# A change to a kernel

A Trainium2 kernel in raw Bass. Each change is traced through the code before it is run; then its result is given, and at the end why.

## The inputs

From the reference program:

~~~python
D_MODEL = 1024
BATCH = 1
SEQ = 1024
DEPTH = 2
EPS = 1e-6
Q_BLOCK = 128
HEAD_DIM = 64
MIX_WIDTH = D_MODEL
A_V = 2 * HEAD_DIM
A_WIDTH = MIX_WIDTH // 2
A_HEADS = A_WIDTH // A_V
B_WINDOWS = (2, 4, 8, 16)
B_GROUPS = len(B_WINDOWS)
B_WIDTH = MIX_WIDTH - A_WIDTH
B_GROUP_DIM = B_WIDTH // B_GROUPS
EVEN_IN = 2 * (2 * A_HEADS * HEAD_DIM) + A_WIDTH + B_WIDTH
C_WIDTH = MIX_WIDTH // 2
CONV_W = 3
D_WIDTH = MIX_WIDTH - C_WIDTH
D_HEADS = D_WIDTH // HEAD_DIM
D_BRANCHES = ((128, 1), (512, 4), (2048, 16))
ODD_IN = 3 * C_WIDTH + 3 * D_WIDTH
D_FF = -(-8 * D_MODEL // (3 * 256)) * 256
N_EVEN = (DEPTH + 1) // 2
N_ODD = DEPTH // 2
kernel_name = "hybrid_diffattn_pool_shortconv_dilated"
_drawn_inputs = setup_inputs
def setup_inputs(seed: int = 0) -> dict:
    key = jax.random.key(seed)
    ks = jax.random.split(key, 24)
    f32 = jnp.float32
    def nrm(k, shape, scale):
        return jax.random.normal(k, shape, f32) * scale
    return {
        "x": nrm(ks[0], (BATCH, SEQ, D_MODEL), 1.0),
        "norm_mix": 1.0 + nrm(ks[1], (DEPTH, D_MODEL), 0.05),
        "norm_ffn": 1.0 + nrm(ks[2], (DEPTH, D_MODEL), 0.05),
        "ev_w_in": nrm(ks[3], (N_EVEN, D_MODEL, EVEN_IN), D_MODEL ** -0.5),
        "ev_w_out": nrm(ks[4], (N_EVEN, MIX_WIDTH, D_MODEL), MIX_WIDTH ** -0.5),
        "ev_q_gain": 1.0 + nrm(ks[5], (N_EVEN, HEAD_DIM), 0.05),
        "ev_k_gain": 1.0 + nrm(ks[6], (N_EVEN, HEAD_DIM), 0.05),
        "ev_lambda_q1": nrm(ks[7], (N_EVEN, HEAD_DIM), 0.1),
        "ev_lambda_k1": nrm(ks[8], (N_EVEN, HEAD_DIM), 0.1),
        "ev_lambda_q2": nrm(ks[9], (N_EVEN, HEAD_DIM), 0.1),
        "ev_lambda_k2": nrm(ks[10], (N_EVEN, HEAD_DIM), 0.1),
        "ev_subln_gain": 1.0 + nrm(ks[11], (N_EVEN, A_V), 0.05),
        "ev_pool_w": nrm(ks[12], (N_EVEN, B_GROUPS, B_GROUP_DIM, B_GROUP_DIM), B_GROUP_DIM ** -0.5),
        "ev_pool_scale": 1.0 + nrm(ks[13], (N_EVEN, B_WIDTH), 0.1),
        "od_w_in": nrm(ks[14], (N_ODD, D_MODEL, ODD_IN), D_MODEL ** -0.5),
        "od_w_out": nrm(ks[15], (N_ODD, MIX_WIDTH, D_MODEL), MIX_WIDTH ** -0.5),
        "od_conv_w": nrm(ks[16], (N_ODD, CONV_W, C_WIDTH), CONV_W ** -0.5),
        "od_q_gain": 1.0 + nrm(ks[17], (N_ODD, HEAD_DIM), 0.05),
        "od_k_gain": 1.0 + nrm(ks[18], (N_ODD, HEAD_DIM), 0.05),
        "ffn_w_gate": nrm(ks[19], (DEPTH, D_MODEL, D_FF), D_MODEL ** -0.5),
        "ffn_w_up": nrm(ks[20], (DEPTH, D_MODEL, D_FF), D_MODEL ** -0.5),
        "ffn_w_down": nrm(ks[21], (DEPTH, D_FF, D_MODEL), D_FF ** -0.5),
    }
def setup_inputs(seed=0):
    import zlib
    import numpy as np
    out = dict(_drawn_inputs(seed))
    spreads = {}
    factors = {'ev_lambda_k1': 170.816,
     'ev_lambda_q2': 6.904,
     'ev_lambda_k2': 8.0,
     'od_q_gain': 8.0,
     'od_k_gain': 8.0,
     'ev_lambda_q1': 64.0}
    for name, (base, spread) in spreads.items():
        noise = np.random.default_rng([zlib.crc32(name.encode()), seed]).standard_normal(out[name].shape)
        drawn = base * np.exp(spread * noise) if base else spread * noise
        out[name] = __import__('jax').numpy.asarray(drawn.astype(out[name].dtype))
    for name, factor in factors.items():
        out[name] = (out[name] * factor).astype(out[name].dtype)
    return out
~~~

## The kernel

This version passes the check below. Parts that the changes do not touch are left out, as marked.

~~~python
from contextlib import ExitStack
import numpy as np
import concourse.bass as bass
from concourse import mybir
F32 = mybir.dt.float32
F32R = mybir.dt.float32r
BF16 = mybir.dt.bfloat16
ALU = mybir.AluOpType
ACT = mybir.ActivationFunctionType
AX_X = mybir.AxisListType.X
P = 128
TOK = 1024
D = 1024
NT = TOK // P
KC = D // P
HALF = 512
# ... lines 17 to 21 left out
HD = 64
UNITS = 4
# ... lines 24 to 42 left out
class Tally:
    def __init__(self, eng, sem):
        self.eng, self.sem, self.n, self.reg = eng, sem, 0, 0
    def did(self, ins):
        ins.then_inc(self.sem, 1)
        self.n += 1
    def wait(self):
        self.eng.wait_ge(self.sem, self.reg + self.n if not isinstance(self.reg, int) else self.n)
    def link(self, ins):
        self.did(ins)
        self.wait()
def trunk(nc, a, out):
    ctx = ExitStack()
    with ctx:
# ... lines 57 to 62 left out
        KB = 1024
# ... lines 64 to 68 left out
        HH = at("HH", [P, KC, TOK], F32R, oHH)
        HL = at("HL", [P, KC, TOK], F32R, oHL)
# ... lines 71 to 74 left out
        Y = at("Y", [P, NT, HALF], F32, oA)
# ... lines 76 to 81 left out
        WVl = at("WVl", [P, KC, HALF], F32R, oC + 16 * KB)
        QK = at("QK", [P, 2 * UNITS, TOK], F32, oC)
        V = at("V", [P, NT, HALF], F32, oV)
        RG = at("RG", [P, 2, KC, P], F32, oRG)
        SQ = [at(f"SQ{b}", [P, HALF], F32, oRG + 2 * KB * b) for b in range(2)]
        QN = [at(f"QN{b}", [P, HALF], F32, oRG + 4 * KB + 2 * KB * b) for b in range(2)]
        QST = [at(f"QST{m}", [P, TOK], F32R, oRG + 4 * KB * m) for m in range(2)]
        RD = at("RD", [P, 2, D], F32, oRD)
        RV = at("RV", [P, 4, HALF], F32, oRD)
        RQ = [at(f"RQ{b}", [P, 2, HALF], F32, oRD + 4 * KB * b) for b in range(2)]
        T0 = at("T0", [P, TOK], F32, oT)
        T1 = at("T1", [P, TOK], F32, oT + 4 * KB)
        DIST = at("DIST", [P, TOK], F32, oT)
        MASK = at("MASK", [P, TOK], F32, oT + 4 * KB)
# ... lines 96 to 98 left out
        IDN = at("IDN", [P, P], F32, oK + 6 * KB)
# ... lines 100 to 104 left out
        K1 = [[at(f"K1{b}{m}", [P, TOK], F32R, oHH + 16 * KB * b + 4 * KB * m) for m in range(2)] for b in range(2)]
        K2 = [[at(f"K2{b}{m}", [P, TOK], F32R, oHH + 16 * KB * b + 8 * KB + 4 * KB * m) for m in range(2)] for b in range(2)]
        BIAS = [at(f"BIAS{m}", [P, TOK], F32, oHL + 4 * KB * m) for m in range(2)]
        PT = [at(f"PT{m}", [P, TOK], F32, oHL + 8 * KB + 4 * KB * m) for m in range(2)]
        PR = [[at(f"PR{m}{b}", [P, TOK], F32, oHL + 16 * KB + 8 * KB * m + 4 * KB * b) for b in range(2)] for m in range(2)]
        YSQ = at("YSQ", [P, NT, HALF], F32, oHH)
        SM = small("SM", 16 + 64)
# ... lines 112 to 121 left out
        DEN = small("DEN", 4)
        RDN = small("RDN", 4)
        SCB = small("SCB", 2)
        YSS = small("YSS", 32)
        YRS = small("YRS", 32)
        LM = small("LM", 6)
        LV = at("LV", [P, 4, HD], F32, oB)
        LJ = at("LJ", [P, HD], F32, oB + 2 * KB)
        assert base + so[0] <= nc.sbuf_top, (base + so[0], nc.sbuf_top)
        PS = ctx.enter_context(nc.psum_tensor("PS", [P, 8 * HALF], F32))
        def bank(b, n=1):
            return PS[:, b * HALF:(b + n) * HALF]
        def sem(name):
            return ctx.enter_context(nc.semaphore(name))
# ... lines 136 to 155 left out
        ja_free = [sems("ja_free0", 2), sems("ja_free1", 3)]
# ... lines 157 to 165 left out
        s_mx = [sems("s_mxA"), sems("s_mxB")]
        s_ex = [sems("s_exA"), sems("s_exB")]
        c_ok = sem("c_ok")
        t_pe = [sems("t_peA"), sems("t_peB")]
        t_ea = [sems("t_eaA"), sems("t_eaB")]
        t_ed = [sems("t_edA"), sems("t_edB")]
        o_pe = [sems("o_peA"), sems("o_peB")]
        o_ok = [sems("o_okA"), sems("o_okB")]
# ... lines 174 to 196 left out
        STACKS = 6
        STACK = [(K1, 0, 0, TOK), (K1, 1, 0, TOK)] + [(QST, m, c0, c1) for c0, c1 in ((0, 256), (256, TOK)) for m in range(2)]
        def halves(m):
            rows = (slice(0, HD), slice(HD, P))
            return rows[m], rows[1 - m]
        def stack(step, b, u):
            into, m, c0, c1 = STACK[step]
            own, other = halves(m)
# ... lines 205 to 210 stand in the diff
            elif n % 2 == 1:
                eng.wait_ge(od_add[n // 2], 4 + 3 * OUT_BANKS + 2 * t + 2)
            else:
                eng.wait_ge(fd_add[n // 2 - 1], 4 + (FG - 1) * OUT_BANKS + 2 * t + 2)
        block = ctx.enter_context(nc.Block())
        @block.sync
        def _(sp):
            def gain(n):
# ... lines 219 to 224 left out
            for L in range(2):
                wi = w_in[L][0].rearrange("(k p) n -> p k n", p=P)
                for h in range(2):
# ... lines 228 to 231 left out
                    sp.dma_start(RV[:], wi[:, 4 * h:4 * h + 4, V_COL[L]:V_COL[L] + HALF]).then_inc(wv_raw[L], 16)
# ... lines 233 to 239 left out
                for s in range(2):
                    for q in range(4):
# ... lines 242 to 244 left out
                        col = QK_COL[L] + HALF * s
                        sp.dma_start(RQ[r % 2][:], wi[:, 2 * q:2 * q + 2, col:col + HALF]).then_inc(wq_raw[L][r % 2], 16)
                sp.wait_ge(uc_done, 4) if L == 0 else sp.wait_ge(ja_free[1][2], 1 + 4)
                sp.dma_start(DIST[:], a["tables"][0]).then_inc(tab_in, 16)
                sp.dma_start(MASK[:], a["tables"][1 + L]).then_inc(tab_in, 16)
# ... lines 250 to 254 left out
                for u in range(UNITS):
# ... lines 256 to 265 left out
                sp.wait_ge(s_pe[1][L], 8 * UNITS)
# ... lines 267 to 269 left out
                def load_gu(c):
                    sp.dma_start(RG[:, 0], wgv[:, :, bass.ds(c * P, P)]).then_inc(gu_raw[L], 16)
                    sp.dma_start(RG[:, 1], wuv[:, :, bass.ds(c * P, P)]).then_inc(gu_raw[L], 16)
# ... lines 273 to 275 left out
                def load_wd(g):
                    sp.wait_ge(wd_lo[L], g)
                    sp.dma_start(RD[:], wdv[bass.ds(g, 1)].rearrange("o p r n -> p (o r) n")).then_inc(wd_raw[L], 16)
# ... lines 279 to 309 left out
        def _(pool):
            nc.gpsimd.memset(IDN[:], 0.0).then_inc(idn_ok, 1)
            nc.gpsimd.memset(EXPO[:], -0.5).then_inc(idn_ok, 1)
            pool.wait_ge(idn_ok, 2)
            nc.gpsimd.affine_select(out=IDN[:], in_=IDN[:], compare_op=ALU.not_equal, fill=1.0, base=0,
# ... lines 315 to 319 left out
            for L in range(2):
# ... lines 321 to 326 left out
                with pool.Fori(0, 2) as it:
                    for b in range(2):
                        for k in range(STACKS):
                            n = STACKS * (5 * L + 2 * it + b + 1) + k
                            src, hi, lo = stack(k, 1 - b, 2 if b else 2 * it + 1)
                            pool.wait_ge(stack_hi, n + 1)
                            pool.wait_ge(stack_lo, n)
                            nc.gpsimd.tensor_tensor(lo, src, hi.bitcast(F32), ALU.subtract).then_inc(stack_lo, 1)
# ... lines 335 to 339 left out
        def _(pe):
            def mm3(dst, lh, ll, rh, rl, first, last):
                pe.matmul(dst, lh, rh, start=first, stop=False)
                pe.matmul(dst, lh, rl, start=False, stop=False)
                return pe.matmul(dst, ll, rh, start=False, stop=last)
            def columns(wh, wl, b0):
                for n in range(2):
                    for k in range(KC):
                        ts = slice(HALF * n, HALF * n + HALF)
                        last = mm3(bank(b0 + n), wh[:, k, :], wl[:, k, :], HH[:, k, ts], HL[:, k, ts], k == 0, k == KC - 1)
                return last
            def norm_transpose(n, t):
# ... lines 352 to 354 left out
                src = (T0, T1)[t % 2]
                for k in range(KC):
                    last = pe.transpose(PS[:, 1024 * (t % 2) + P * k:1024 * (t % 2) + P * k + P], src[:, P * k:P * k + P], IDN[:])
                last.then_inc(tp_done, 1)
            def value_tile(L, t):
# ... lines 360 to 362 left out
                for k in range(KC):
# ... lines 364 to 367 left out
                    last = mm3(bank(4 + t % 4), HH[:, k, ts], HL[:, k, ts], WVh[:, at_k, :], WVl[:, at_k, :], k == 0, k == KC - 1)
                last.then_inc(v_pe, 1)
            def down_tile(lh, ll, ck, wh, wl, t, n0, done, added):
                ts = slice(P * t, P * t + P)
                for n in range(2):
                    pe.wait_ge(added, n0 + 2 * t + n + 1)
                    cs = slice(HALF * n, HALF * n + HALF)
                    for r in range(2):
                        last = mm3(bank(4 + n + 2 * (t % 2)), lh[:, ck + r, ts], ll[:, ck + r, ts], wh[:, r, cs], wl[:, r, cs],
                                   r == 0, r == 1)
                    last.then_inc(done, 1)
            def score(L, m, b, g, i):
                pe.wait_ge(s_mx[m][L], g + i + 1)
                keys = P * (i + 1)
                for c0 in range(0, keys, HALF):
                    c1 = min(keys, c0 + HALF)
                    q, dst = QST[m][:, P * i:P * i + P], PS[:, 1024 * m + c0:1024 * m + c1]
# ... lines 385 to 412 stand in the diff
                pe.sem_inc(bank_free[L], NT)
            pe.wait_ge(idn_ok, 3)
            for L in range(2):
                if L == 0:
                    for t in range(NT + 2):
                        if t < NT:
                            norm_transpose(0, t)
# ... lines 420 to 438 left out
                with pe.Fori(0, 2) as i:
                    for j in range(per):
                        pe.wait_ge(ja_lo[L], per * i + j + 1)
                        pe.wait_ge(ja_free[L][j % pairs], per // pairs * i + j // pairs + 1)
                        s = j % 2
                        columns(WGh[0][:, s], WGl[0][:, s], 2 * (j % pairs)).then_inc(ja_pe[L], 1)
                for p in range(pairs):
                    pe.wait_ge(ja_free[L][p], 1 + 2 * per // pairs)
                with pe.Fori(0, 2) as s:
                    def qk_turn(t):
                        pe.wait_ge(qk_n, 2 * NT * L + NT * s + t + 1)
                        for j in range(4):
                            last = pe.transpose(bank(t)[:, P * j:P * j + P], QN[t % 2][:, P * j:P * j + P], IDN[:])
                        last.then_inc(qk_tp, 1)
                    for q in range(4):
                        pe.wait_ge(wq_lo, 8 * L + 4 * s + q + 1)
                        for t in range(NT):
# ... lines 456 to 458 left out
                            for r in range(2):
                                last = mm3(bank(t), HH[:, 2 * q + r, ts], HL[:, 2 * q + r, ts], WQh[q % 2][:, r, :], WQl[q % 2][:, r, :],
                                           q == 0 and r == 0, q == 3 and r == 1)
                            if q == 3:
                                last.then_inc(qk_pe, 1)
                                if t >= 4:
                                    qk_turn(t - 4)
                        if q < 3:
                            last.then_inc(wq_pe[L], 1)
                    for t in range(4, NT):
                        qk_turn(t)
                pe.wait_ge(bank_free[L], 8 + 2 * NT)
                with pe.Fori(0, 2) as it:
                    for b in range(2):
                        u = 2 * it + b
                        g, h = 16 * it + 8 * b, 8 * it + 4 * b
                        stacks = STACKS * (5 * L + 2 * it + b)
                        pe.wait_ge(staged[b], 64 * (2 * L + it) + 64)
# ... lines 477 to 501 stand in the diff
                    pe.wait_ge(uc_done, 4)
                    pe.wait_ge(s_mx[1][0], 1 + 8 * UNITS)
                    for c in range(4):
                        for n in range(2):
                            if c >= 2:
                                pe.wait_ge(uh_lo[0], c - 1)
                            pe.matmul(bank(2 * (c % 2) + n), PW[:, c, :], U[:, c, HALF * n:HALF * n + HALF],
                                      start=True, stop=True).then_inc(mx_pe, 1)
                def turn_y(j):
                    if L == 0:
# ... lines 512 to 519 stand in the diff
                        last = pe.transpose(PS[:, 1024 * (j % 2) + P * t:1024 * (j % 2) + P * t + P], Y[:, t, P * j:P * j + P], IDN[:])
                    last.then_inc(yt_pe, 1)
                if L == 1:
                    for j in range(4):
# ... lines 524 to 530 stand in the diff
                    if g == 2:
                        pe.wait_ge(yt_lo, 4 * L + 4)
                    n = 2 * L + 1
                    if g == 3:
                        pe.wait_ge(yt_lo, 4 * L + 4)
                    for t in range(NT):
                        down_tile(HH, HL, 2 * pair, WDh, WDl, t, g * OUT_BANKS, od_pe[L], od_add[L])
                        if L == 0 and g == 0 and t % 2 == 1:
# ... lines 539 to 569 left out
        def _(act):
            act.dma_start(SM[:], a["small"]).then_inc(const_in, 16)
            act.dma_start(COLS[:], a["columns"]).then_inc(const_in, 16)
            for j, nm in enumerate(("ev_lambda_q1", "ev_lambda_k1", "ev_lambda_q2", "ev_lambda_k2")):
                act.dma_start(LV[:, j, :], a[nm].broadcast_to([P, HD])).then_inc(lam_in, 16)
            def copy(dst, src, **kw):
                return nc.scalar.activation(dst, src, ACT.Copy, **kw)
# ... lines 577 to 581 left out
            def norm_hi(n, t):
                act.wait_ge(tp_done, NT * n + t + 1)
                src = PS[:, 1024 * (t % 2):1024 * (t % 2) + 1024].rearrange("p (k c) -> p k c", c=P)
                copy(HH[:, :, P * t:P * t + P], src).then_inc(hh_done, 1)
            def value_out(L, t):
                act.wait_ge(v_pe, NT * L + t + 1)
                copy(V[:, t, :], bank(4 + t % 4)).then_inc(v_out, 1)
            def split_v(L, h):
# ... lines 590 to 592 left out
                ks = slice(4 - 4 * h, 8 - 4 * h)
                copy(WVh[:, ks, :], RV[:]).then_inc(wv_hi, 1)
            def split_job(L, j):
# ... lines 596 to 600 left out
                copy(WGh[0][:, j % 2], RG[:, j % 2]).then_inc(ja_hi[L], 1)
            def split_qk(L, r):
# ... lines 603 to 609 left out
                copy(WQh[r % 2][:], RQ[r % 2][:]).then_inc(wq_hi, 1)
            for L in range(2):
# ... lines 612 to 614 left out
                for t in range(NT + 3):
# ... lines 616 to 621 left out
                    if L == 0 and t == 2:
                        act.wait_ge(lam_sum, 2)
                        nc.scalar.activation(LM[:, 2:4], LM[:, 0:2], ACT.Exp).then_inc(lam_exp, 1)
# ... lines 625 to 633 left out
                for j in range(jobs):
                    act.wait_ge(ja_pe[L], j + 1)
                    if L == 0:
                        if j > 0:
                            act.wait_ge(uc_done, j)
                        copy(T0[:], PS[:, 1024 * (j % 2):1024 * (j % 2) + 1024]).then_inc(ja_free[0][j % 2], 1)
                    elif j % 3 == 0:
                        if j > 0:
                            act.wait_ge(ja_free[1][1], 1 + j // 3)
                        copy(T0[:], bank(0, 2)).then_inc(ja_free[1][0], 1)
# ... lines 644 to 647 left out
                def qk_out(s, t):
# ... lines 649 to 651 left out
                    copy(dst, bank(t).rearrange("p (j c) -> p j c", c=P), scale=GQ[:, c:c + 1]).then_inc(bank_free[L], 1)
                act.wait_ge(consts_ok, 3)
                for s in range(2):
                    for r in ((2, 3, 4), (6, 7))[s]:
                        split_qk(L, r)
                    for t in range(NT):
# ... lines 658 to 660 left out
                        nc.scalar.activation(SQ[t % 2][:], bank(t), ACT.Square).then_inc(qk_sq, 1)
# ... lines 662 to 667 left out
                def stack_high(k, b, u):
                    src, hi, _lo = stack(k, b, u)
                    copy(hi, src).then_inc(stack_hi, 1)
                act.wait_ge(bank_free[L], 8 + 2 * NT)
                for k in range(STACKS):
                    stack_high(k, 0, 0)
                with act.Fori(0, 2) as it:
                    for b in range(2):
                        g = 16 * it + 8 * b
# ... lines 677 to 690 stand in the diff
                            if L == 0:
                                if i > 0:
                                    turned(0, i - 1)
# ... lines 694 to 708 stand in the diff
                                    for k in (2, 3):
# ... lines 710 to 718 stand in the diff
                    act.wait_ge(yt_pe, 4 * L + j + 1)
                    kw = dict(scale=SUBG[:, 0:1]) if L == 0 else {}
                    copy(HH[:, (0, 4)[L] + j, :], PS[:, 1024 * (j % 2):1024 * (j % 2) + 1024], **kw).then_inc(yt_hi, 1)
                def split_o(g):
                    act.wait_ge(wo_raw[L], 16 * (g + 1))
                    if g == 0:
                        if L == 0:
                            act.wait_ge(mx_pe, 8)
                        else:
                            act.wait_ge(uh_lo[1], 4)
                    else:
                        act.wait_ge(od_pe[L], g * OUT_BANKS)
# ... lines 731 to 742 stand in the diff
                        copy(HH[:, 4 + c, :], PS[:, 1024 * (c % 2):1024 * (c % 2) + 1024], scale=PSC[:, c:c + 1]).then_inc(uh_hi[0], 1)
                    split_o(0)
                    act.wait_ge(y_ms, 1)
                    act.wait_ge(y_ok, NT)
                    act.wait_ge(consts_ok, 3)
# ... lines 748 to 754 stand in the diff
                        y_hi(j)
                    split_o(0)
                for g in range(1, 4):
                    split_o(g)
                n = 2 * L + 1
                def split_gu(c, p):
                    act.wait_ge(gu_raw[L], 32 * c + 32)
                    if isinstance(c, int) and c < 2:
                        act.wait_ge(yt_pe, 4 * L + 4)
                        act.wait_ge(o_pe[0][L], 8 * UNITS)
                        if L == 1:
                            act.wait_ge(o_pe[1][L], 8 * UNITS)
                    else:
                        act.wait_ge(gu_pe[L], c - 1)
                    copy(WGh[p][:], RG[:]).then_inc(w_hi[L], 1)
                def split_d(g):
# ... lines 771 to 775 left out
                    copy(WDh[:], RD[:]).then_inc(wd_hi[L], 1)
                def silu(c):
                    act.wait_ge(gu_pe[L], c + 1)
                    nc.scalar.activation(T0[:], bank(0, 2), ACT.Silu).then_inc(silu_ok[L], 1)
                def hidden_hi(c, slot):
                    act.wait_ge(mul_ok[L], c + 1)
                    copy(HIDh[:, slot, :], T1[:]).then_inc(hid_hi[L], 1)
# ... lines 783 to 808 left out
        def _(dve):
            seq = Tally(dve, dve_seq)
            v = nc.vector
            def low(dst, src, hi):
                return v.tensor_tensor(dst, src, hi.bitcast(F32), ALU.subtract)
            dve.wait_ge(const_in, 32)
            v.tensor_scalar(GQ[:, 0:1], GQ[:, 0:1], HD ** -0.5, None, ALU.mult).then_inc(consts_ok, 1)
            v.tensor_scalar(GQ[:, 2:3], GQ[:, 2:3], HD ** -0.5, None, ALU.mult).then_inc(consts_ok, 1)
            v.tensor_scalar(SUBG, SUBG, 1.0 - LAMBDA_INIT, None, ALU.mult).then_inc(consts_ok, 1)
            dve.wait_ge(lam_in, 64)
            for j in range(2):
                v.tensor_tensor_reduce(out=LJ[:], in0=LV[:, 2 * j, :], in1=LV[:, 2 * j + 1, :], scale=1.0, scalar=0.0,
                                       op0=ALU.mult, op1=ALU.add, accum_out=LM[:, j:j + 1]).then_inc(lam_sum, 1)
                dve.wait_ge(lam_sum, j + 1)
            def norm_mean(n, t):
                dve.wait_ge(sq_done, NT * n + t + 1)
                v.tensor_scalar(MSQ[:, t:t + 1], SSQ[:, t:t + 1], 1.0 / D, EPS, ALU.mult, ALU.add).then_inc(ms_done, 1)
            def norm_apply(n, t):
# ... lines 827 to 832 left out
                v.scalar_tensor_tensor(out=(T0, T1)[t % 2][:], in0=X[:, t, :], scalar=RST[:, t:t + 1], in1=GB[:],
                                       op0=ALU.mult, op1=ALU.mult).then_inc(hn_done, 1)
            def norm_lo(n, t):
                dve.wait_ge(hh_done, NT * n + t + 1)
                cols = slice(P * t, P * t + P)
                src = PS[:, 1024 * (t % 2):1024 * (t % 2) + 1024].rearrange("p (k c) -> p k c", c=P)
                low(HL[:, :, cols], src, HH[:, :, cols]).then_inc(ht_done, 1)
            def split_v(L, h):
                dve.wait_ge(wv_hi, 2 * L + h + 1)
                ks = slice(4 - 4 * h, 8 - 4 * h)
                low(WVl[:, ks, :], RV[:], WVh[:, ks, :]).then_inc(wv_lo, 1)
# ... lines 844 to 849 left out
            def add(done, added, n, t, h):
                dve.wait_ge(done, n + 1)
                xs = X[:, t, HALF * h:HALF * h + HALF]
                v.tensor_tensor(xs, bank(4 + h + 2 * (t % 2)), xs, ALU.add).then_inc(added, 1)
            for L in range(2):
# ... lines 855 to 857 left out
                for t in range(NT + 3):
                    if L == 1 and t < NT:
                        if t == 0:
                            dve.wait_ge(fd_add[0], 4 + (FG - 1) * OUT_BANKS)
                        for h in range(2):
                            add(fd_pe[0], fd_add[0], (FG - 1) * OUT_BANKS + 2 * t + h, t, h)
# ... lines 864 to 875 left out
                if L == 0:
                    dve.wait_ge(lam_exp, 1)
                    seq.link(v.tensor_tensor(LM[:, 4:5], LM[:, 2:3], LM[:, 3:4], ALU.subtract))
                    seq.link(v.tensor_scalar(LM[:, 5:6], LM[:, 4:5], -1.0, -LAMBDA_INIT, ALU.mult, ALU.add))
                if L == 0:
                    for c, w in enumerate(POOL_W):
                        if c < 2:
                            split_job(0, c + 2)
                        dve.wait_ge(ja_free[0][c % 2], 1 + c // 2 + 1)
                        src, sh = T0[:], 1
                        while sh < w:
                            dst = T1[:] if src is not T1 and sh in (1, 4) else U[:, c, :]
                            seq.did(v.tensor_copy(dst[:, 0:sh], src[:, 0:sh]))
                            seq.link(v.tensor_tensor(dst[:, sh:TOK], src[:, sh:TOK], src[:, 0:TOK - sh], ALU.add))
                            src, sh = dst, 2 * sh
                        seq.link(v.tensor_tensor(src[:, 0:16], src[:, 0:16], SM[:, 16 + 16 * c:32 + 16 * c], ALU.mult))
                        v.scalar_tensor_tensor(out=U[:, c, :], in0=src, scalar=1.0 / w, in1=T0[:],
                                               op0=ALU.mult, op1=ALU.subtract).then_inc(uc_done, 1)
                else:
                    for c in range(4):
                        for j in range(3):
                            if 3 * c + j + 2 < 12:
                                split_job(1, 3 * c + j + 2)
                            if j == 1:
                                dve.wait_ge(ja_pe[1], 3 * c + 2)
                                dve.wait_ge(ja_free[1][0], 1 + c + 1)
                                v.tensor_tensor(T1[:], bank(2, 2), T0[:], ALU.mult).then_inc(ja_free[1][1], 1)
                                dve.wait_ge(ja_free[1][1], 1 + c + 1)
                                seq.link(v.tensor_scalar(U[:, c, :], T1[:], CW[:, 8 + c:9 + c], None, ALU.mult))
                                for back in (1, 2):
                                    w = CW[:, 8 - 4 * back + c:9 - 4 * back + c]
                                    seq.link(v.scalar_tensor_tensor(out=U[:, c, back:TOK], in0=T1[:, 0:TOK - back], scalar=w,
                                                                    in1=U[:, c, back:TOK], op0=ALU.mult, op1=ALU.add))
                            if j == 2:
                                dve.wait_ge(ja_pe[1], 3 * c + 3)
                                v.tensor_tensor(U[:, c, :], bank(4, 2), U[:, c, :], ALU.mult).then_inc(ja_free[1][2], 1)
                split_qk(L, 0)
                split_qk(L, 1)
                def qk_stats(s, t):
                    b = t % 2
                    dve.wait_ge(qk_sq, 2 * NT * L + NT * s + t + 1)
                    seq.link(v.tensor_reduce(QSS[:, 8 * b:8 * b + 8], SQ[b][:].rearrange("p (g d) -> p g d", d=HD), AX_X, ALU.add))
                    v.tensor_scalar(QMS[:, 8 * b:8 * b + 8], QSS[:, 8 * b:8 * b + 8], 1.0 / HD, EPS, ALU.mult,
                                    ALU.add).then_inc(qk_ms, 1)
                def qk_apply(s, t):
# ... lines 921 to 924 left out
                    if L == 0:
                        dst = QN[b][:].rearrange("p (h m d) -> p m h d", m=2, d=HD)
                        src = bank(t).rearrange("p (m h d) -> p m h d", m=2, d=HD)
                        by = QRS[:, 8 * b:8 * b + 8].rearrange("p (m h o) -> p m h o", m=2, o=1).broadcast_to([P, 2, 4, HD])
                    else:
                        dst = QN[b][:].rearrange("p (g d) -> p g d", d=HD)
                        src = bank(t).rearrange("p (g d) -> p g d", d=HD)
                        by = QRS[:, 8 * b:8 * b + 8].rearrange("p (g o) -> p g o", o=1).broadcast_to([P, 8, HD])
                    v.tensor_tensor(dst, src, by, ALU.mult).then_inc(qk_n, 1)
# ... lines 934 to 942 left out
                    qk_apply(s, NT - 1)
                dve.wait_ge(tab_in, 32 * L + 32)
                dve.wait_ge(qk_pe, 2 * NT * L + 2 * NT)
                for k in range(STACKS):
                    src, hi, lo = stack(k, 0, 0)
                    dve.wait_ge(stack_hi, STACKS * 5 * L + k + 1)
                    if k > 0:
# ... lines 950 to 956 stand in the diff
                        u = 2 * it + b
                        g, h4 = 16 * it + 8 * b, 8 * it + 4 * b
                        def biased(m, i):
# ... lines 960 to 1015 stand in the diff
                                    scaled(1, i - 1)
# ... lines 1017 to 1026 stand in the diff
                    if L == 0:
                        v.scalar_tensor_tensor(out=HL[:, c, :], in0=src, scalar=SUBG[:, 0:1], in1=HH[:, c, :].bitcast(F32),
                                               op0=ALU.mult, op1=ALU.subtract).then_inc(yt_lo, 1)
                    else:
                        low(HL[:, c, :], src, HH[:, c, :]).then_inc(yt_lo, 1)
                def split_o(g):
                    dve.wait_ge(wo_hi, 4 * L + g + 1)
                    low(WDl[:], RD[:], WDh[:]).then_inc(wo_lo, 1)
                n = 2 * L + 1
                if L == 0:
                    for t in range(NT):
                        dve.wait_ge(y_sq, t + 1)
                        seq.did(v.tensor_reduce(YSS[:, 4 * t:4 * t + 4], YSQ[:, t, :].rearrange("p (h d) -> p h d", d=P),
                                                AX_X, ALU.add))
                    seq.wait()
                    v.tensor_scalar(YSS[:], YSS[:], 1.0 / P, EPS, ALU.mult, ALU.add).then_inc(y_ms, 1)
                    for c in range(4):
                        dve.wait_ge(uh_hi[0], c + 1)
                        v.scalar_tensor_tensor(out=HL[:, 4 + c, :], in0=PS[:, 1024 * (c % 2):1024 * (c % 2) + 1024],
                                               scalar=PSC[:, c:c + 1], in1=HH[:, 4 + c, :].bitcast(F32),
                                               op0=ALU.mult, op1=ALU.subtract).then_inc(uh_lo[0], 1)
                    split_o(0)
                    dve.wait_ge(y_rs, 1)
                    for t in range(NT):
                        ys = Y[:, t, :].rearrange("p (h d) -> p h d", d=P)
                        by = YRS[:, 4 * t:4 * t + 4].rearrange("p (h o) -> p h o", o=1).broadcast_to([P, 4, P])
                        v.tensor_tensor(ys, ys, by, ALU.mult).then_inc(y_ok, 1)
                    for j in range(4):
                        for t in range(2 * j, 2 * j + 2):
                            for h in range(2):
                                add(od_pe[0], od_add[0], 2 * t + h, t, h)
# ... lines 1058 to 1067 left out
                for g in range(first, 3):
# ... lines 1069 to 1071 left out
                    for t in range(NT):
                        for h in range(2):
                            add(od_pe[L], od_add[L], g * OUT_BANKS + 2 * t + h, t, h)
# ... lines 1075 to 1081 left out
                def product(c):
# ... lines 1083 to 1085 left out
                    v.tensor_tensor(T1[:], bank(2, 2), T0[:], ALU.mult).then_inc(mul_ok[L], 1)
# ... lines 1087 to 1090 left out
                for t in range(NT + 3):
                    if t < NT:
                        if t == 0:
                            dve.wait_ge(od_add[L], 4 + 3 * OUT_BANKS)
                        for h in range(2):
                            add(od_pe[L], od_add[L], 3 * OUT_BANKS + 2 * t + h, t, h)
# ... lines 1097 to 1109 left out
                def half_step(s, c, grp, more):
# ... lines 1111 to 1113 left out
                    for k in range(8):
                        t, h = 4 * (s % 2) + k // 2, k % 2
                        add(fd_pe[L], fd_add[L], grp * OUT_BANKS + 2 * t + h, t, h)
# ... lines 1117 to 1133 left out
def columns_of(inputs):
    gains = [np.tile(np.asarray(inputs[n])[0], 2)[:, None] for n in ("ev_q_gain", "ev_k_gain", "od_q_gain", "od_k_gain")]
    taps = np.asarray(inputs["od_conv_w"])[0].reshape(12, P).T
    scale = np.asarray(inputs["ev_pool_scale"])[0].reshape(4, P).T
    return np.ascontiguousarray(np.concatenate(gains + [taps, scale, np.asarray(inputs["ev_subln_gain"]).T], axis=1))
def kernel(**inputs):
# ... lines 1140 to 1147 left out
    out = nc.dram_tensor("out_x", (1, TOK, D), F32, kind="ExternalOutput").ap()
# ... lines 1149 to 1151 left out
~~~

## The check

Each version is built for the chip and then run in the instruction-level simulator with its race detector on. The run must end, and the outputs must be finite and agree with the reference within bounds. A version can fail by a data race, a semaphore race, a deadlock, NaN or inf, wrong values, a read of memory that it has not written, or a refusal by the build. The simulator fills memory that was never written with NaN and refuses most reads of bytes that still belong to an earlier tile.

## Change 1, to the kernel above

~~~diff
--- before.py
+++ after.py
@@ -205,6 +205,11 @@
             dst = into[b][m] if into is K1 else into[m]
             row = UNITS + u if into is K1 else u
             return QK[own, row, c0:c1], dst[own, c0:c1], dst[other, c0:c1]
+        TURNS = [(m, i, c) for i in range(NT) for m in range(2) for c in range(i // 4 + 1)]
+        def turn_bank(L, m, i, c):
+            return bank(4 + c) if L == 0 else bank(4 + TURNS.index((m, i, c)) % 3)
+        def weighed(L, m, i):
+            return bank(6 + i % 2)[:, 0:P] if L == 0 else bank(7)[:, P * (i % 2) + HD * m:P * (i % 2) + HD * m + HD]
         def last_ready(eng, n, t):
             if n == 0:
                 eng.wait_ge(x_in[t // 2], 16)
@@ -385,28 +390,36 @@
                     pe.matmul(dst, q, K1[b][m][:, c0:c1], start=True, stop=False)
                     last = pe.matmul(dst, q, K2[b][m][:, c0:c1], start=False, stop=True)
                 last.then_inc(s_pe[m][L], 1)
-            def turn(L, m, g, i):
+            def turn(L, m, g, h, i):
                 if L == 0:
                     pe.wait_ge(c_ok, g + i + 1)
                 else:
                     pe.wait_ge(s_ex[m][L], g + i + 1)
-                for j in range(i + 1):
-                    last = pe.transpose(PS[:, 4 * HALF + P * j:4 * HALF + P * j + P], PR[m][i % 2][:, P * j:P * j + P], IDN[:])
+                for c in range(i // 4 + 1):
+                    if L == 1 and TURNS.index((m, i, c)) >= 3:
+                        m0, i0, c0 = TURNS[TURNS.index((m, i, c)) - 3]
+                        if c0 == 0:
+                            pe.wait_ge(t_ea[m0][1], g + i0 + 1)
+                        else:
+                            pe.wait_ge(t_ed[m0][1], h + i0 - 3)
+                    for j in range(4 * c, min(4 * c + 4, i + 1)):
+                        last = pe.transpose(turn_bank(L, m, i, c)[:, P * (j - 4 * c):P * (j - 4 * c) + P],
+                                            PR[m][i % 2][:, P * j:P * j + P], IDN[:])
                 last.then_inc(t_pe[m][L], 1)
             def weigh(L, m, u, g, h, i):
                 pe.wait_ge(t_ea[m][L], g + i + 1)
-                if i >= 4:
-                    pe.wait_ge(t_ed[m][L], h + i - 3)
+                if L == 1 and i >= 4:
+                    pe.wait_ge(t_ed[m][1], h + i - 3)
                 pe.wait_ge(o_ok[m][L], g + i + 1)
                 w, off = (P, u * P) if L == 0 else (HD, u * P + HD * m)
                 for j in range(i + 1):
-                    last = pe.matmul(bank(6 + m)[:, 0:w], PT[m][:, P * j:P * j + P], V[:, j, bass.ds(off, w)],
+                    last = pe.matmul(weighed(L, m, i), PT[m][:, P * j:P * j + P], V[:, j, bass.ds(off, w)],
                                      start=(j == 0), stop=(j == i))
                 last.then_inc(o_pe[m][L], 1)
             for L in range(2):
-                for f in ja_free[L] + [s_mx[0][L], s_mx[1][L], o_ok[0][L], o_ok[1][L]]:
+                for f in ja_free[L] + [s_mx[0][L], s_mx[1][L]]:
                     pe.sem_inc(f, 1)
-                for f in (t_pe[0][L], t_pe[1][L]):
+                for f in (t_pe[0][L], t_pe[1][L], o_ok[0][L], o_ok[1][L]):
                     pe.sem_inc(f, 2)
                 for f in (od_add[L], fd_add[L]):
                     pe.sem_inc(f, 4)
@@ -477,25 +490,29 @@
                         pe.wait_ge(stack_lo, stacks + 4)
                         score(L, 0, b, g, 0)
                         score(L, 1, b, g, 0)
+                        if L == 0:
+                            score(0, 0, b, g, 1)
                         for i in range(NT):
-                            if i == 1:
+                            if i == 0:
                                 pe.wait_ge(stack_lo, stacks + STACKS)
-                            if i < NT - 1:
-                                score(L, 0, b, g, i + 1)
                             if L == 0:
+                                if i < NT - 1:
+                                    score(L, 1, b, g, i + 1)
                                 if i > 0:
                                     weigh(L, 0, u, g, h, i - 1)
+                                if i < NT - 2:
+                                    score(L, 0, b, g, i + 2)
+                                turn(L, 0, g, h, i)
+                            else:
+                                if i < NT - 1:
+                                    score(L, 0, b, g, i + 1)
+                                if i > 0:
+                                    weigh(L, 1, u, g, h, i - 1)
+                                turn(L, 0, g, h, i)
                                 if i < NT - 1:
                                     score(L, 1, b, g, i + 1)
-                                turn(L, 0, g, i)
-                            else:
-                                if i > 0:
-                                    weigh(L, 1, u, g, h, i - 1)
-                                turn(L, 0, g, i)
-                                if i < NT - 1:
-                                    score(L, 1, b, g, i + 1)
+                                turn(L, 1, g, h, i)
                                 weigh(L, 0, u, g, h, i)
-                                turn(L, 1, g, i)
                         weigh(L, L, u, g, h, NT - 1)
                 if L == 0:
                     pe.wait_ge(pw_in, 16)
@@ -512,8 +529,8 @@
                         pe.wait_ge(y_ok, NT)
                         pe.wait_ge(uh_lo[0], 3 + j % 2)
                     else:
-                        pe.wait_ge(o_ok[0][1], 1 + 8 * UNITS)
-                        pe.wait_ge(o_ok[1][1], 1 + 8 * UNITS)
+                        pe.wait_ge(o_ok[0][1], 2 + 8 * UNITS)
+                        pe.wait_ge(o_ok[1][1], 2 + 8 * UNITS)
                     if j >= 2:
                         pe.wait_ge(yt_lo, 4 * L + j - 1)
                     for t in range(NT):
@@ -524,7 +541,7 @@
                         turn_y(j)
                 pe.wait_ge(uh_lo[L], 4)
                 for m in range(L + 1):
-                    pe.wait_ge(o_ok[m][L], 1 + 8 * UNITS)
+                    pe.wait_ge(o_ok[m][L], 2 + 8 * UNITS)
                 for g in range(4):
                     pair = OUT_ORDER[L][g]
                     pe.wait_ge(wo_lo, 4 * L + g + 1)
@@ -677,14 +694,19 @@
                         following = (1 - b, 2 if b else 2 * it + 1)
                         def expo(m, i):
                             act.wait_ge(s_mx[m][L], g + i + 2)
-                            c = 2 * m + i % 2
+                            c = m + 2 * (i % 2)
                             pr = PR[m][i % 2][:, 0:P * (i + 1)]
                             nc.scalar.activation(pr, pr, ACT.Exp, bias=NMX[:, c:c + 1], scale=-1.0,
                                                  accum_out=DEN[:, c:c + 1]).then_inc(s_ex[m][L], 1)
                         def turned(m, i):
                             act.wait_ge(t_pe[m][L], g + i + 3)
-                            w = min(HALF, P * (i + 1))
-                            copy(PT[m][:, 0:w], bank(4)[:, 0:w]).then_inc(t_ea[m][L], 1)
+                            w = P * (i + 1) if L == 0 else min(HALF, P * (i + 1))
+                            src = PS[:, 4 * HALF:4 * HALF + w] if L == 0 else turn_bank(1, m, i, 0)[:, 0:w]
+                            copy(PT[m][:, 0:w], src).then_inc(t_ea[m][L], 1)
+                        def scaled(i):
+                            act.wait_ge(o_pe[0][0], g + i + 1)
+                            c = 2 * (i % 2)
+                            copy(Y[:, i, bass.ds((2 * it + b) * P, P)], weighed(0, 0, i), scale=RDN[:, c:c + 1]).then_inc(o_ok[0][0], 1)
                         expo(0, 0)
                         expo(1, 0)
                         for i in range(NT):
@@ -694,15 +716,16 @@
                                 if i < NT - 1:
                                     expo(0, i + 1)
                                     expo(1, i + 1)
+                                if i > 0:
+                                    scaled(i - 1)
                                 if i == NT - 2:
                                     for k in (2, 3):
                                         stack_high(k, *following)
                             else:
-                                if i > 0:
-                                    turned(1, i - 1)
+                                turned(0, i)
                                 if i < NT - 1:
                                     expo(0, i + 1)
-                                turned(0, i)
+                                turned(1, i)
                                 if i < NT - 1:
                                     expo(1, i + 1)
                                 if i == NT - 2:
@@ -710,9 +733,12 @@
                                         stack_high(k, *following)
                             if i in (2, 3):
                                 stack_high(i - 2, *following)
+                        if L == 0:
+                            turned(0, NT - 1)
                         for k in (4, 5):
                             stack_high(k, *following)
-                        turned(1 if L else 0, NT - 1)
+                        if L == 0:
+                            scaled(NT - 1)
                 act.wait_ge(stack_hi, STACKS * 5 * (L + 1))
                 act.wait_ge(stack_lo, STACKS * 5 * (L + 1))
                 def y_hi(j):
@@ -731,12 +757,11 @@
                     copy(WDh[:], RD[:]).then_inc(wo_hi, 1)
                 if L == 0:
                     for t in range(NT):
-                        act.wait_ge(o_ok[0][0], 1 + 8 * UNITS)
+                        act.wait_ge(o_ok[0][0], 2 + 8 * UNITS)
                         nc.scalar.activation(YSQ[:, t, :], Y[:, t, :], ACT.Square).then_inc(y_sq, 1)
                     for c in range(4):
                         act.wait_ge(mx_pe, 2 * c + 2)
                         if c == 0:
-                            act.wait_ge(t_ed[0][0], 4 * UNITS)
                             act.wait_ge(c_ok, 8 * UNITS)
                             act.wait_ge(o_pe[0][0], 8 * UNITS)
                             act.wait_ge(const_in, 32)
@@ -748,7 +773,7 @@
                     for j in range(4):
                         y_hi(j)
                 else:
-                    act.wait_ge(o_ok[1][1], 1 + 8 * UNITS)
+                    act.wait_ge(o_ok[1][1], 2 + 8 * UNITS)
                     for c in range(4):
                         copy(HH[:, c, :], U[:, c, :]).then_inc(uh_hi[1], 1)
                     for j in range(4):
@@ -950,7 +975,13 @@
                         dve.wait_ge(stack_lo, STACKS * 5 * L + k)
                     v.tensor_tensor(lo, src, hi.bitcast(F32), ALU.subtract).then_inc(stack_lo, 1)
                 att = Tally(dve, att_seq[L])
-                per_iter = 2 * (1 + 8 * 3) if L == 0 else 2 * (2 + 16)
+                def bias(m, b, hd):
+                    att.did(v.scalar_tensor_tensor(out=BIAS[m if L else b][:], in0=DIST[:], scalar=SM[:, bass.ds(hd + 8 * L, 1)],
+                                                   in1=MASK[:], op0=ALU.mult, op1=ALU.add))
+                for m in range(L + 1):
+                    bias(m, 0, m)
+                per_iter = 2 * (1 + 8 * 2) if L == 0 else 2 * (2 + 16)
+                before = att.n
                 with dve.Fori(0, 2) as it:
                     att.reg = per_iter * it
                     for b in range(2):
@@ -960,56 +991,53 @@
                             dve.wait_ge(s_pe[m][L], g + i + 1)
                             dve.wait_ge(t_pe[m][L], g + i + 1) if m <= L else None
                             dve.sem_inc(waited, 1)
-                            keys, c = P * (i + 1), 2 * m + i % 2
-                            bias = BIAS[m if L else 0][:, P * (7 - i):TOK]
-                            v.tensor_tensor_reduce(out=PR[m][i % 2][:, 0:keys], in0=PS[:, 1024 * m:1024 * m + keys], in1=bias,
+                            keys, c = P * (i + 1), m + 2 * (i % 2)
+                            table = BIAS[m if L else b][:, P * (7 - i):TOK]
+                            v.tensor_tensor_reduce(out=PR[m][i % 2][:, 0:keys], in0=PS[:, 1024 * m:1024 * m + keys], in1=table,
                                                    scale=-1.0, scalar=3.0e38, op0=ALU.add, op1=ALU.min,
                                                    accum_out=NMX[:, c:c + 1]).then_inc(s_mx[m][L], 1)
                         def turned(m, i):
                             if i >= 4:
                                 dve.wait_ge(t_pe[m][L], g + i + 3)
                                 w = P * (i + 1)
-                                v.tensor_copy(PT[m][:, HALF:w], bank(5)[:, 0:w - HALF]).then_inc(t_ed[m][L], 1)
+                                v.tensor_copy(PT[m][:, HALF:w], turn_bank(1, m, i, 1)[:, 0:w - HALF]).then_inc(t_ed[m][1], 1)
                         def combine(i):
-                            c0, c1 = i % 2, 2 + i % 2
+                            c0 = 2 * (i % 2)
                             dve.wait_ge(s_ex[0][0], g + i + 1)
                             dve.wait_ge(s_ex[1][0], g + i + 1)
-                            att.did(v.reciprocal(RDN[:, c0:c0 + 1], DEN[:, c0:c0 + 1]))
-                            att.link(v.reciprocal(RDN[:, c1:c1 + 1], DEN[:, c1:c1 + 1]))
-                            att.link(v.tensor_scalar(SCB[:, c0:c0 + 1], RDN[:, c1:c1 + 1], DEN[:, c0:c0 + 1], LM[:, 5:6],
+                            dve.wait_ge(o_ok[0][0], g + i + 1)
+                            att.link(v.reciprocal(RDN[:, c0:c0 + 2], DEN[:, c0:c0 + 2]))
+                            att.link(v.tensor_scalar(SCB[:, i % 2:i % 2 + 1], RDN[:, c0 + 1:c0 + 2], DEN[:, c0:c0 + 1], LM[:, 5:6],
                                                      ALU.mult, ALU.mult))
                             ks = slice(0, P * (i + 1))
-                            v.scalar_tensor_tensor(out=PR[0][c0][:, ks], in0=PR[1][c0][:, ks], scalar=SCB[:, c0:c0 + 1],
-                                                   in1=PR[0][c0][:, ks], op0=ALU.mult, op1=ALU.add).then_inc(c_ok, 1)
+                            v.scalar_tensor_tensor(out=PR[0][i % 2][:, ks], in0=PR[1][i % 2][:, ks], scalar=SCB[:, i % 2:i % 2 + 1],
+                                                   in1=PR[0][i % 2][:, ks], op0=ALU.mult, op1=ALU.add).then_inc(c_ok, 1)
                         def scaled(m, i):
-                            c = 2 * m + i % 2
-                            if L == 1:
-                                dve.wait_ge(s_ex[m][1], g + i + 1)
-                                att.link(v.reciprocal(RDN[:, c:c + 1], DEN[:, c:c + 1]))
-                            dve.wait_ge(o_pe[m][L], g + i + 1)
-                            w, off = (P, u * P) if L == 0 else (HD, u * P + HD * m)
-                            v.tensor_scalar(Y[:, i, bass.ds(off, w)], bank(6 + m)[:, 0:w], RDN[:, c:c + 1], None,
-                                            ALU.mult).then_inc(o_ok[m][L], 1)
-                        for m in range(L + 1):
-                            hd = u if L == 0 else 2 * u + m
-                            att.link(v.scalar_tensor_tensor(out=BIAS[m][:], in0=DIST[:], scalar=SM[:, bass.ds(hd + 8 * L, 1)],
-                                                            in1=MASK[:], op0=ALU.mult, op1=ALU.add))
+                            c = m + 2 * (i % 2)
+                            dve.wait_ge(s_ex[m][1], g + i + 1)
+                            att.link(v.reciprocal(RDN[:, c:c + 1], DEN[:, c:c + 1]))
+                            dve.wait_ge(o_pe[m][1], g + i + 1)
+                            v.tensor_scalar(Y[:, i, bass.ds(u * P + HD * m, HD)], weighed(1, m, i), RDN[:, c:c + 1], None,
+                                            ALU.mult).then_inc(o_ok[m][1], 1)
+                        def next_bias(m):
+                            if L == 0:
+                                dve.wait_ge(s_mx[1][0], g + 1)
+                            else:
+                                dve.wait_ge(s_mx[m][1], g + 9)
+                            bias(m, 1 - b, u + 1 if L == 0 else 2 * u + 2 + m)
+                        att.wait()
                         biased(0, 0)
                         biased(1, 0)
                         for i in range(NT):
                             if L == 0:
-                                if i > 0:
-                                    turned(0, i - 1)
                                 if i < NT - 1:
                                     biased(0, i + 1)
+                                if i == 1:
+                                    next_bias(0)
                                 combine(i)
-                                if i > 0:
-                                    scaled(0, i - 1)
                                 if i < NT - 1:
                                     biased(1, i + 1)
                             else:
-                                if i > 0:
-                                    turned(1, i - 1)
                                 if i < NT - 1:
                                     biased(0, i + 1)
                                 if i > 0:
@@ -1017,10 +1045,14 @@
                                 turned(0, i)
                                 if i < NT - 1:
                                     biased(1, i + 1)
+                                turned(1, i)
                                 scaled(0, i)
-                        turned(L, NT - 1)
-                        scaled(L, NT - 1)
-                    assert att.n == per_iter, att.n
+                                if i == NT - 2:
+                                    next_bias(0)
+                                    next_bias(1)
+                        if L == 1:
+                            scaled(1, NT - 1)
+                    assert att.n == per_iter + before, att.n
                 def y_lo(j):
                     dve.wait_ge(yt_hi, 4 * L + j + 1)
                     src, c = PS[:, 1024 * (j % 2):1024 * (j % 2) + 1024], (0, 4)[L] + j
~~~

### Trace

**Step 1, the hunks in order.**
- `TURNS`, `turn_bank`, `weighed`: transposes use banks 4 and 5 for L=0, and banks 4, 5, 6 in rotation for L=1. Weighed sums use bank 6 or 7 by `i % 2` for L=0, and four 64-column slots of bank 7 for L=1.
- `turn`, `weigh`: new waits on `t_ea`/`t_ed`; `t_ed` only for L=1; `o_ok` seeded 2.
- PE loop: scores run further ahead, and `stack_lo` is waited for at i=0.
- `turn_y` and the output projection: thresholds become `2 + 8 * UNITS`.
- ACT: column `m + 2 * (i % 2)`, a wider `turned`, a new `scaled` for L=0, new order, `t_ed[0][0]` wait removed.
- DVE: `BIAS` prefetch, double-width reciprocal, new `att` counts, L=0 `scaled` removed, L=1 order changed.

**Step 2, the L=0 transposes and PT.** Could `turn(i)` overwrite banks 4-5 before ACT has copied them? PE issues `weigh(0, i-1)` first, which waits for `t_ea >= g+i`. ACT `turned(0, i)` waits for `t_pe >= g+i+3`, meaning 2 seeds and g+i+1 turns. Since `weigh(i-1)` precedes that turn and matmuls complete in order, PT[0] is free. The copy of `P*(i+1)` columns reaches 1024 at i=7, exactly banks 4-5. This holds.

**Step 3, the L=0 sums.** `weigh(i)` waits for `o_ok >= g+i+1`. With seed 2 that is g+i-1 copies, so `scaled(i-2)` has left bank `6 + i % 2`. For i=0, g=0 the seed suffices; for i=2 the value 3 needs one copy; for i=7, g=24 the value 32 needs 30 copies, through i=5. Each bank has one group and one reader, ordered both ways. The scale `RDN[:, 2*(i%2)]` is written by the linked reciprocal before `c_ok`, which leads through turn and weigh to `o_pe`. Its reuse in `combine(i)` waits for `o_ok >= g+i+1`, the end of `scaled(i-2)`. A `[P,1]` scale on ACT is legal.

**Step 4, columns and counts.** L=0 columns are (0,1) for even i and (2,3) for odd i, inside `DEN` and `RDN` of 4. `expo(m,i)` may overwrite DEN after `biased(m,i)`, and DVE issues that after the linked reads of `combine(i-2)`. Links for L=0 number 8*2+1 per block, 34 per trip. For L=1, 16 reciprocals and 2 biases give 36. `before` is 1 or 2, and the wait value `per_iter * it + n` includes it. The assertion holds.

**Step 5, the bias prefetch.** At L=0, i=1 the table `BIAS[1-b]` is rewritten after `s_mx[1][0] >= g+1`, which means all reads of the previous block are done. At L=1, i=6 the wait `g+9` means seed 1 and all eight tables of this block read. `att.wait()` precedes `biased(0,0)`. The last prefetch indexes SM column 4 for L=0, or 16 and 17 for L=1, inside 80; its result is unused. The initial bias overwrites HL only after `qk_pe >= 2 * NT * L + 2 * NT`. The last L=1 bias is covered by the link in `scaled(1, 7)` before the final `o_ok[1][1]`. Nothing is lost here.

**Step 6, does L=0 deadlock?** Before its loop, PE issues scores (0,0), (1,0), (0,1). The third waits for `biased(0,0)`, which needs only the first. In trip i, `score(1,i+1)` needs `biased(1,i)`; `weigh(i-1)` needs ACT's `turned(i-1)`, first in ACT's trip; `score(0,i+2)` needs `biased(0,i+1)`, which needs turn i-1. `turn(i)` needs `combine(i)`, whose exponentials were issued a trip earlier and whose `o_ok` needs `scaled(i-2)`. At the end, ACT runs `turned(7)`, stacks, then `scaled(7)`, while PE has issued `weigh(7)`. `score(0,1)` reads QST columns 128-255, covered by `stacks + 4`. No cycle appears.

**Step 7, the L=1 transpose rotation.** Indices 0-7 cover i=0..3, with four per i after that, 24 in all. Index 9, (0,4,1), waits for index 6, (0,3,0), by `t_ea`. Index 12, (0,5,0), waits for index 9 by `t_ed[0] >= h+1`, set by the DVE copy of i=4. Index 23, (1,7,1), waits for 20, (0,7,0). Since 24 divides by 3, the next block starts at bank 4, and both final weighs have waited for their `t_ea` and `t_ed`. ACT's order `turned(0,i)`, `expo(0,i+1)`, `turned(1,i)`, `expo(1,i+1)` meets each PE wait. The rotation is sound.

**Step 8, is bank 7 safe for L=1?** The lines are `bank(7)[:, P * (i % 2) + HD * m:...]`, PE's matmul into it, and DVE's `v.tensor_scalar(Y..., weighed(1, m, i), RDN...)`. Slots are: (0,even) 0-63, (1,even) 64-127, (0,odd) 128-191, (1,odd) 192-255. Each slot is reused after its own `o_ok`, so bytes do not overlap. The accumulation groups are sequential on PE, so the bank-wide clear of `start` breaks no open sum, and it leaves finished data alone.

The bank itself is another matter. The Trainium skill's PSUM page says a TensorE write and a VectorE read of one bank and quadrant at once collide even at disjoint columns.

Take block 0. PE trip 1 issues `score(0,2)`, `weigh(1,0)`, `turn(0,1)`, `score(1,2)`, `turn(1,1)`, `weigh(0,1)`. `weigh(1,0)` raises `o_pe[1]` to 1, and DVE's `scaled(1,0)` may then read columns 64-127. `weigh(0,1)` writes columns 128-191. Its waits are `t_ea[0] >= 2` (ACT) and `o_ok[0] >= 2`, already met by the seed. The waits between are `s_ex[0] >= 2`, `s_mx[1] >= 3` (`biased(1,1)`, issued in DVE trip 0 before `scaled(1,0)`), `s_ex[1] >= 2`, and `t_ea[0] >= 1` for index 3. None depends on `scaled(1,0)` having finished.

**Step 9, the opposite pair and later trips.** `scaled(0,i)` reads bank 7 after `weigh(0,i)`. PE goes on to `score(0,i+2)`, which waits for `biased(0,i+1)`, issued before that read, then to `weigh(1,i)`, which waits for `t_ea[1]`, `o_ok[1] >= g+i+1` and, from i=4, `t_ed[1]`. DVE's `turned(1,i)` comes before `scaled(0,i)`, so `t_ed` does not close it either. With i=0, the read of columns 0-63 and the write of 64-127 are unordered. For i >= 4, `t_ed[0]` does put `scaled(1,i-1)` before `weigh(0,i)`, but the pair of this step stays open in every trip. The old form kept `m` in separate banks `6 + m` with seed 1, so one wait protected the whole bank.

**Step 10, the tail.** `2 + 8 * UNITS` is 34 = 2 + 32, for all three users. The removed `t_ed[0][0]` has no L=0 producer, and PT order follows `o_pe`. HL writes by DVE come after the prefetches on the same engine, with `att.link` waits in between that cover them. YSQ overwrites K1[0]/K2[0] only after both stack counts.

**Step 11, weighing.** L=0 holds, values and counts look right, and no deadlock was found. The L=1 sharing of bank 7 leaves PE writes and DVE reads unordered at bank level, in each block. The forecast is that the detector reports a PSUM bank conflict in layer 1's attention. The remaining doubt is whether it flags disjoint columns on the schedule that occurs.

Verdict before the run: it fails with a data race (chance of passing: 24 in 100).

### Result

The version failed with a data race.

~~~text
PsumBankConflict: PSUM bank conflict (core 0): DVE READ(PS) and the earlier PE WRITE(PS) both use PSUM bank 7, partitions 0-31, and nothing orders them: the earlier instruction is PE instruction #6326 and engine DVE is only synchronized with PE instructions through #6323.
Prior Instruction I-5232 :  PE Matmult out=[dt.float32@PS_set+3648:[[4096, 128], [1, 64]]] in=[dt.float32@V_69_set:R[PE_tmp_5230][[4096, 128], [1, 64]], dt.float32@PT1_100_set:[[1024, 128], [1, 128]]] start_tensor_calc=True stop_tensor_calc=True tile_size=(128, 128) tile_position=(0, 0)  update:S[o_peB1]++1
Current Instruction I-11226 : DVE TensorScalarPtr out=[dt.float32@Y_60_set:R[DVE_tmp_11224][[4096, 128], [1, 64]]] in=[dt.float32@PS_set+3584:[[4096, 128], [1, 64]], dt.float32@RDN_117_set:[[4, 128], [1, 1]]] op0=AluOpType.mult reverse0=False op1=AluOpType.bypass reverse1=False apply_transpose=False is_tensor_scalar_addr=False is_scalar_tensor_tensor=False is_tensor_tensor_scan=False negate_second_output=False  update:S[o_okA1]++1
~~~

## Trying a fix

Step 9 found it. PS+3648 is bank 7, column 64: PE's `weigh(1, 0)`, updating `o_peB1`. DVE's read at PS+3584, updating `o_okA1`, is `scaled(0, 0)`. Step 8's opposite pair is equally open. Each `weigh` needs the other `m`'s latest `scaled` finished.

~~~diff
--- before.py
+++ after.py
@@ -412,4 +412,6 @@
                     pe.wait_ge(t_ed[m][1], h + i - 3)
                 pe.wait_ge(o_ok[m][L], g + i + 1)
+                if L == 1:
+                    pe.wait_ge(o_ok[1 - m][1], g + i + 2 + m)
                 w, off = (P, u * P) if L == 0 else (HD, u * P + HD * m)
                 for j in range(i + 1):
~~~

With seed 2, `g + i + 3` puts `scaled(0, i)` before `weigh(1, i)`, and `g + i + 2` puts `scaled(1, i - 1)` before `weigh(0, i)`, across blocks too. Bank 7 thus alternates strictly. DVE reaches each awaited read using only PE work issued earlier, so no cycle is expected. The rotation and seeds stay. The risk is a second fault hidden behind the first, in layer 1 or in its tail. Chance of passing: 83 in 100.

The patched version passed the check.

The run confirms that the message is gone and that nothing hidden behind it shows; the patched version was not run on a chip. The patch cures the fault. From `i` = 4 on its wait for m=0 adds nothing, since `t_ed[0]` already gives that order. It gives up overlapping one `m`'s `weigh` with the other's `scaled`, so in layer 1 each sum is read before the next one is written, and seed 2 and the four slots no longer let two sums stand unread. Separate banks `6 + m`, seed 1 and a two-bank rotation would be another way, which was not run.

## Why change 1 failed

The rule is in the Trainium skill's PSUM page: PE and DVE may not touch one bank and quadrant at the same time, even at disjoint columns. Before the change each `m` had its own `bank(6 + m)` with seed 1, so the wait for its own `o_ok` ordered the whole bank.

On a chip the result could be wrong: where the two accesses overlap in time, the page says, `PSUM_COLLISION` is raised and the reader mostly gets wrong data (not run).

The trace in hindsight. Steps 8 and 9 decided the case and hold. Step 9's pair at i=0 is the one the run reported; step 8's pair, `weigh(0,1)` against `scaled(1,0)`, follows from the same printed waits but was not shown by a run. The patched version closes both. Step 10 speaks of three users of the threshold 34, while the diff changes five waits to it, all consistent with the seed of 2. The result settles the doubt left in step 11: the detector does flag disjoint columns of one bank. The counts in steps 3, 4 and 7 (seeds, 34 and 36 links, the 24-entry rotation) recount correctly, and the patched version keeps those lines.

To carry over. When a change moves two producers' outputs into column slots of one PSUM bank, check that each PE write is ordered, one way or the other, with the DVE or ACT accesses to every slot of that bank in the same quadrants, and not only with those to its own slot; disjoint columns and a raised semaphore seed give no bank-level order.
